# A change to a kernel

A Trainium2 kernel in raw Bass. Each change is traced through the code before it is run; then its result is given, and at the end why.

## The inputs

From the reference program:

~~~python
D_MODEL = 1024
BATCH = 1
SEQ = 256
DEPTH = 2
CHUNK = 64
EPS = 1e-6
HEAD_DIM = 64
ATTN_WIDTH = D_MODEL // 2
ATTN_HEADS = ATTN_WIDTH // HEAD_DIM
ROPE_DIM = HEAD_DIM // 4
ROPE_THETA = 500000.0
IDX_HEADS = 4
IDX_DIM = 64
IDX_SCALE = (IDX_DIM ** -0.5) * (IDX_HEADS ** -0.5)
TOPK_MAX = 256
QBLOCK = 64
CONV_WIDTH = D_MODEL // 2
CONV_GROUPS = 8
CONV_K = 3
N_BRANCH = 2
MLP_HIDDEN = 4 * D_MODEL
PROJ_SIZES = (ATTN_WIDTH, ATTN_WIDTH, ATTN_WIDTH, IDX_HEADS * IDX_DIM, IDX_DIM, IDX_HEADS,
              CONV_WIDTH, CONV_WIDTH, CONV_WIDTH, N_BRANCH * D_MODEL)
IN_COLS = sum(PROJ_SIZES)
DEPTH_2 = 1
N_HEADS_A = 8
N_KV_A = 2
GROUP_A = N_HEADS_A // N_KV_A
N_HEADS_B = 8
WINDOW = 128
WIN_BLOCK = 128
T5_BUCKETS = 32
T5_MAX_DIST = 128
GRID_W = 64
NA_ROWS = 8
NA_COLS = 16
PEER_HEADS = 8
PEER_KEYS = 128
N_EXPERTS = PEER_KEYS * PEER_KEYS
PEER_QDIM = 256
PEER_HALF = PEER_QDIM // 2
PEER_TOPK = 16
PEER_CHUNK = 128
NEG = -1e30
W_QA = N_HEADS_A * HEAD_DIM
def setup_inputs(seed=0):
    out = dict(first_inputs(seed))
    for name, value in second_inputs(seed + 1).items():
        if name != "x":
            out[name + "_2"] = value
    return out
def setup_inputs(seed=0):
    import zlib
    import numpy as np
    out = dict(_drawn_inputs(seed))
    spreads = {}
    factors = {'norm1_g_2': 4.387,
     'sink_a_2': 64.0,
     'out_norm_a_2': 58.667,
     'out_norm_b_2': 51.328,
     'final_g_2': 23.235,
     'norm2_g_2': 13.419}
    for name, (base, spread) in spreads.items():
        noise = np.random.default_rng([zlib.crc32(name.encode()), seed]).standard_normal(out[name].shape)
        drawn = base * np.exp(spread * noise) if base else spread * noise
        out[name] = __import__('jax').numpy.asarray(drawn.astype(out[name].dtype))
    for name, factor in factors.items():
        out[name] = (out[name] * factor).astype(out[name].dtype)
    return out
~~~

## The kernel

This version passes the check below. Parts that the changes do not touch are left out, as marked.

~~~python
import math
import numpy as np
from contextlib import ExitStack
import concourse.bass as bass
from concourse import mybir
F32 = mybir.dt.float32
F32R = mybir.dt.float32r
U32 = mybir.dt.uint32
ALU = mybir.AluOpType
ACT = mybir.ActivationFunctionType
AX = mybir.AxisListType
ENG = mybir.EngineType
P = 128
T, D = 256, 1024
NT, KD = T // P, D // P
# ... lines 16 to 23 left out
HID = 4 * D
# ... lines 25 to 53 left out
class Line:
    def __init__(self, eng, sem):
        self.eng, self.sem, self.n, self.seen = eng, sem, 0, {}
    def wait(self, *marks):
        for mark in marks:
            if mark is None:
                continue
            sem, value = mark
            if isinstance(value, int):
                if self.seen.get(sem.name, 0) >= value:
                    continue
                self.seen[sem.name] = value
            self.eng.wait_ge(sem, value)
    def done(self, instruction):
        instruction.then_inc(self.sem, 1)
        self.n += 1
        return self.sem, self.n
    def go(self, marks, method, *args, **kw):
        self.wait(*marks)
        return self.done(method(*args, **kw))
    def restart(self):
        self.n, self.seen = 0, {}
def build(nc, stream, x_in, gains2, gain_cols, conv_w, w_ada, b_ada, c_cols, kept_in, rope_in, na_mask_in,
          t5_in, t5_hot, rpb_pad, sinks, sub_keys, gain_out, out):
    ctx = ExitStack()
    with ctx:
        def sb(c, name, shape, dt=F32):
            return c.enter_context(nc.sbuf_tensor(name, shape, dt))
        def sem(name):
            return ctx.enter_context(nc.semaphore(name))
        t5_dram = nc.dram_tensor("t5_by_distance", [1, H * T5_W], F32, kind="Internal").ap()
        t5_rows = nc.dram_tensor("t5_rows", [P, H * T5_W], F32, kind="Internal").ap()
        rpb_rows = nc.dram_tensor("rpb_rows", [GRID_W, H * NA_DR * P], F32, kind="Internal").ap()
        x_dram = nc.dram_tensor("x_parked", [NT, P, D], F32, kind="Internal").ap()
        ada_dram = nc.dram_tensor("ada_rows", [ADA_GROUPS, D], F32, kind="Internal").ap()
        raw = sb(ctx, "raw", [P, RING, PIECE])
        w_hi = sb(ctx, "w_hi", [P, RING, PIECE], F32R)
        w_lo = sb(ctx, "w_lo", [P, RING, PIECE], F32R)
        sb(ctx, "gap_before_u", [P, U_SHIFT])
        u_hi = sb(ctx, "u_hi", [P, KD, T], F32R)
        u_lo = sb(ctx, "u_lo", [P, KD, T], F32R)
        sb(ctx, "gap_behind_u", [P, U_REST])
        a_hi = sb(ctx, "a_hi", [P, 2, T], F32R)
        a_lo = sb(ctx, "a_lo", [P, 2, T], F32R)
        kept = sb(ctx, "kept", [P, 2 * P + PT + 2 * LAYERS * KD])
        ident, iota, iota16 = kept[:, 0:P], kept[:, P:2 * P], kept[:, 2 * P:2 * P + PT]
        gains = kept[:, 2 * P + PT:].rearrange("p (g k) -> p g k", g=2 * LAYERS)
# ... lines 101 to 106 stand in the diff
        bank = [ctx.enter_context(nc.psum_tensor(f"bank{i}", [P, 512], F32)) for i in range(8)]
        landed = [sem(f"landed{i}") for i in range(RING)]
        s_hi = sem("s_hi")
        s_split = sem("s_split")
        s_used = sem("s_used")
        s_relu = sem("s_relu")
        s_act = sem("s_act")
        s_kept, s_cw, s_rope, s_c = (sem(n) for n in (
            "s_kept", "s_cw", "s_rope", "s_c"))
        s_t5, s_t5w, s_t5b, s_na, s_gain2, s_sink, s_naw, s_sk = (sem(n) for n in (
            "s_t5", "s_t5w", "s_t5b", "s_na", "s_gain2", "s_sink", "s_naw", "s_sk"))
        s_wada = [sem(f"s_wada{i}") for i in range(ADA_RING)]
        s_biased = sem("s_ada_biased")
        s_ada = sem("s_ada")
        s_ahi, s_alo = sem("s_ada_hi"), sem("s_ada_lo")
        s_asum = sem("s_ada_sum")
        s_row = sem("s_ada_row")
        s_stored = sem("s_ada_stored")
        s_free = sem("s_ada_row_free")
        s_ada1, s_ada2 = sem("s_ada_norm1"), sem("s_ada_rest")
        s_x = [sem(f"s_x{i}") for i in range(2 * NT)]
        s_t5r = sem("s_t5r")
        s_t5c = sem("s_t5c")
        s_park, s_back, s_out = sem("s_park"), sem("s_back"), sem("s_out")
        s_z = sem("s_z")
        s_chain = sem("s_chain")
        s_eq = sem("s_eq")
        s_hs = sem("s_hs")
        s_g = sem("s_g")
        s_m = sem("s_m")
        s_kept_g = sem("s_kept_g")
        s_mu = sem("s_mu")
        s_ah = sem("s_ah")
        s_al = sem("s_al")
# ... lines 141 to 147 stand in the diff
        bank_marks = [[None, None], [None, None]]
        def dyn(k):
            return at["quads"] * k
        def split_hi(c):
            s = c % RING
            nc.scalar.wait_ge(landed[s], dyn(16) + 16 * (c // RING + 1))
            if c >= RING:
                nc.scalar.wait_ge(s_used, dyn(RING) + (c - RING + 1))
            nc.scalar.activation(w_hi[:, s, :], raw[:, s, :], ACT.Copy).then_inc(s_hi, 1)
        def split_lo(c):
            s = c % RING
            nc.vector.wait_ge(s_hi, dyn(RING) + (c + 1))
            nc.vector.tensor_tensor(w_lo[:, s, :], raw[:, s, :], w_hi[:, s, :].bitcast(F32),
                                    ALU.subtract).then_inc(s_split, 1)
        def split(c):
            split_hi(c)
            split_lo(c)
        def next_piece(last=False):
            c = at["piece"]
            at["piece"] = c + 1
            if not last:
                split(c + AHEAD)
            nc.tensor.wait_ge(s_split, dyn(RING) + (c + 1))
            return c % RING
        def used(instruction):
            instruction.then_inc(s_used, 1)
# ... lines 174 to 199 left out
        def piece_a(o, lhs, ks, width, first, final, banks=()):
            s = next_piece()
            for j, k in enumerate(ks):
                for tt in range(NT):
# ... lines 204 to 206 left out
                    for n in range(width // 512):
                        col = j * width + n * 512
# ... lines 209 to 211 left out
                        if last and width == D:
                            bank_marks[tt][n] = PE.done(i) if tt + n < NT else None
            m = used(i)
            if final and width == D:
# ... lines 216 to 220 left out
        norm_late, junk_mark, got_sums = [], [None], [None]
# ... lines 222 to 226 left out
                M.matmul(bank[b][:, :], one_r[:, 0:1].to_broadcast([P, P]), one_r[:, 0:1].to_broadcast([P, 512]),
                         start=True, stop=True, skip_group_check=True)
        def transposes(b, sources, marks):
            take(b)
            PE.wait(*marks)
            for j, src in enumerate(sources):
                i = M.transpose(bank[b][:, j * P:(j + 1) * P], src, ident)
            return PE.done(i)
        def split_bank(src, hi, lo, mark, extra=()):
            m = AC.go((mark, *extra), S.activation, hi, src, ACT.Copy)
            return VE.go((m, mark), V.tensor_tensor, lo, src, hi.bitcast(F32), ALU.subtract), m
        def root(ss, n, m, width=1):
            v, minus_half, y, t = (ss[:, j, 0:n] for j in (1, 2, 3, 4))
            guess = ROOT_GUESS + 0.5 * math.log2(width) * 2 ** 23
            m1 = VE.go((m,), V.tensor_scalar, y.bitcast(U32), v.bitcast(U32), -0.5, guess, ALU.mult, ALU.add)
            m = VE.go((m,), V.tensor_scalar, minus_half, v, -0.5 / width, None, ALU.mult)
            VE.wait(m1)
            marks = [m] * n
            for _ in range(3):
                for i in range(n):
                    c = slice(i, i + 1)
                    marks[i] = VE.go((marks[i],), V.scalar_tensor_tensor, t[:, c], y[:, c], minus_half[:, c], y[:, c],
                                     ALU.mult, ALU.mult)
                for i in range(n):
                    c = slice(i, i + 1)
# ... lines 252 to 257 stand in the diff
                m = AC.go((marks[tt][n], junk_mark[0]), S.activation, junk, src[:, tt, cols], ACT.Square,
# ... lines 259 to 267 stand in the diff
            if scale is None:
                m = VE.go((bank_marks[tt][n],), V.tensor_tensor, cols, cols, bank[b][:, :], ALU.add)
            else:
                m = VE.go((bank_marks[tt][n], scale[1]), V.scalar_tensor_tensor, cols, bank[b][:, :],
                          scale[0][:, tt:tt + 1], cols, ALU.mult, ALU.add)
            free[b] = (m,)
            return m
        def held_pieces(count, lhs, acc, steps, whole=False, ahead=True):
            c = at["piece"]
            next_piece(not ahead)
            at["piece"] += count - 1
            for tt in range(NT):
                for n in range(2):
                    cols = slice(n * 512, (n + 1) * 512)
                    for j in range(count):
                        if tt == n == 0 and j:
                            nc.tensor.wait_ge(s_split, dyn(RING) + (c + j + 1))
                        s = (c + j) % RING
                        i = mm3(acc[tt][n], *lhs(j, tt), w_hi[:, s, cols], w_lo[:, s, cols],
                                whole and j == 0, j == count - 1)
                        if tt + n == NT:
                            i.then_inc(s_used, 1)
                    bank_marks[tt][n] = PE.done(i) if tt + n < NT else (s_used, dyn(RING) + (c + count))
                    next(steps, None)
            return list(range(c + AHEAD + 1, c + AHEAD + count))
        def added_and_turned(count, lhs, acc, x, gain, first_bank, scale=None):
            marks, turned, ready = [[None, None], [None, None]], {}, []
            turn_bank = (first_bank, 9 - first_bank, 6, 7, 0, 1, 2, 3)
            def turn(k, tt):
                if tt == 0:
                    take(turn_bank[k])
                PE.wait(marks[tt][k // 4], (s_kept, 16))
                i = M.transpose(bank[turn_bank[k]][:, tt * P:(tt + 1) * P], x[:, tt, k * P:(k + 1) * P], ident)
                if tt == NT - 1:
                    turned[k] = PE.done(i)
            def lower(k):
                src = bank[turn_bank[k]][:, 0:T]
                m1 = AC.go((turned[k],), S.activation, u_hi[:, k, :], src, ACT.Copy, scale=gain[:, k:k + 1])
# ... lines 306 to 309 left out
            def steps():
                marks[0][0] = add_chunk(x, 0, 0, scale)
                yield
                marks[0][1] = add_chunk(x, 0, 1, scale)
                squares(x, space_junk, 5, marks, 0)
                yield
                marks[1][0] = add_chunk(x, 1, 0, scale)
# ... lines 317 to 319 left out
                marks[1][1] = add_chunk(x, 1, 1, scale)
# ... lines 321 to 336 left out
            return ready, marks
# ... lines 338 to 343 left out
        def attention(tt, nk, q, k, v, bias, bias_mark, buf, o, marks, pairs, sink=None):
            p, pt = buf["p"], buf["pt"]
            mx, nm, sm, ri, es = (buf["rows"][:, j, :] for j in range(5))
            for hp in range(H // 2):
                sbank = buf["score_banks"][hp]
                take(sbank)
                PE.wait(*marks)
# ... lines 351 to 353 left out
                m = PE.done(i)
# ... lines 355 to 369 left out
            if sink is not None:
                e_m = AC.go((m,), S.activation, es, es, ACT.Exp)
            for h in range(H):
                m1 = AC.go((m,), S.activation, p[:, h, 0:nk], p[:, h, 0:nk], ACT.Exp,
# ... lines 374 to 383 left out
            for kt in range(nk // P):
                for g in range(2):
# ... lines 386 to 392 left out
                    else:
                        e1 = AC.go((t, buf.get("pt_free")), S.activation, dst, src, ACT.Copy)
# ... lines 395 to 407 left out
            t = PE.done(i)
# ... lines 409 to 414 left out
            buf["done"] = m
# ... lines 416 to 421 left out
        ph1 = ctx.enter_context(ExitStack())
        x = sb(ph1, "x", [P, NT, D])
        xn = sb(ph1, "xn", [P, NT, D])
        space = sb(ph1, "space", [P, 4, D])
# ... lines 426 to 431 left out
        gains_b = sb(ph1, "gains_b", [P, 2, D])
        gate1 = sb(ph1, "gate1", [P, D])
        gcol = sb(ph1, "gcol", [P, 2, KD])
        acol = sb(ph1, "acol", [P, 4, KD])
        st2, sst = sb(ph1, "st2", [P, 6, NT]), sb(ph1, "sst", [P, 2, 6, NT])
# ... lines 437 to 483 left out
        G.wait_ge(s_x[1], 16)
        G.dma_start(hot, t5_hot).then_inc(s_t5, 16)
        G.dma_start(t5, t5_in).then_inc(s_t5, 16)
        G.dma_start(c_col, c_cols).then_inc(s_c, 16)
        G.dma_start(rope_t[:, :, :].rearrange("p a n -> p (a n)"), rope_in).then_inc(s_rope, 16)
        G.dma_start(cw_all[:, :, :], conv_w).then_inc(s_cw, 16)
        nc.vector.memset(prod[:, :, 0:TAPS - 1], 0.0)
        G.wait_ge(s_t5c, 1)
        G.dma_start(t5_dram.rearrange("a (h n) -> (a h) n", h=H), t5_row).then_inc(s_t5w, 16)
        def after_piece(n):
            G.wait_ge(s_used, n)
        G.wait_ge(s_t5w, 16)
        for j in range(8):
            after_piece(20 + 2 * j)
            n = GRID_W // 8
            G.dma_start(rpb_rows[j * n:(j + 1) * n], rpb_pad.partition_broadcast(n).rearrange(
                "p a n -> p (a n)")).then_inc(s_naw, 16)
        for j in range(8):
            after_piece(20 + 2 * (8 + j))
            n = P // 8
            G.dma_start(t5_rows[j * n:(j + 1) * n], t5_dram.partition_broadcast(n).rearrange(
                "p a n -> p (a n)")).then_inc(s_t5r, 16)
        def after_tile(n):
            G.wait_ge(s_relu, n)
        def load_ada(layer, n):
            k = layer * ADA_PER_LAYER * KD + n
            if k >= ADA_RING:
                G.wait_ge(s_ada, k - ADA_RING + 1)
            G.dma_start(ada_raw[:, n % ADA_RING, :], w_ada[k]).then_inc(s_wada[n % ADA_RING], 16)
        def start_ada(layer):
            after_tile(layer * KH + 1)
        def store_ada(g):
            G.wait_ge(s_row, g + 1)
            G.dma_start(ada_dram[g:g + 1, :], ada_row).then_inc(s_stored, 16)
            G.wait_ge(s_stored, 16 * (g + 1))
            G.dma_start(ada_dram[g:g + 1, :], b_ada[g:g + 1, :], accum_op=ALU.add).then_inc(s_biased, 16)
            G.sem_inc(s_free, 1)
        G.sem_inc(s_free, 1)
        start_ada(0)
        for g in range(ADA_PER_LAYER):
            for k in range(KD):
                load_ada(0, g * KD + k)
            if g:
                store_ada(g - 1)
# ... lines 528 to 533 stand in the diff
        keep_clock(4, 20)
        split_hi(0)
        split_lo(0)
        u_ready = []
        for k, b in enumerate((5, 0, 1, 2, 3, 6, 7, 4)):
            i = transposes(b, [x[:, tt, k * P:(k + 1) * P] for tt in range(NT)], (*x_marks[0], *x_marks[1], (s_kept, 16)))
            m1 = AC.go((i, (s_kept, 16)), S.activation, u_hi[:, k, :], bank[b][:, 0:T], ACT.Copy,
                       scale=first_gain[:, k:k + 1])
            m = VE.go((m1, i, (s_kept, 16)), V.scalar_tensor_tensor, u_lo[:, k, :], bank[b][:, 0:T],
                      first_gain[:, k:k + 1], u_hi[:, k, :].bitcast(F32), ALU.mult, ALU.subtract)
            free[b] = (m1, m)
            u_ready.append((m1, m))
        for c in range(1, AHEAD):
            split(c)
        for tt in range(NT):
            got_sums[0] = squares(x, space_junk, 5, x_marks, tt)
        for layer in range(LAYERS):
            U = (u_hi, u_lo)
            got = {}
            def main_part():
                plan = [("iq", iqT, 0, 2), ("ik", ikT, 0, 1), ("k", kT, 0, 2), ("k", kT, 2, 2),
                        ("q", qT, 0, 2), ("q", qT, 2, 2)]
                for n, (name, dst, f, parts) in enumerate(plan):
                    b = 5 - n % 2
                    take(b)
# ... lines 559 to 562 left out
                    if name == "ik":
                        m = AC.go((m,), S.activation, ikT[0:DH + 32, :], bank[b][0:DH + 32, 0:T], ACT.Copy)
                    else:
                        m = AC.go((m,), S.activation, dst[:, f:f + 2, :].rearrange("p a n -> p (a n)"), bank[b][:, :],
# ... lines 567 to 576 left out
                for tt in range(NT):
                    mv = AC.go((m, got["rm"]), S.activation, v_sb[:, tt, :], bank[tt][:, :], ACT.Copy,
# ... lines 579 to 582 left out
                for f in (0, 2):
                    for name in ("cC", "ch"):
# ... lines 585 to 589 left out
                        if name == "cC":
                            mc = AC.go((m, got.get("prod")), S.activation, cc[:, 0, :], bank[b][:, :], ACT.Copy)
# ... lines 592 to 622 left out
                def sigmoid_part(f, m):
                    got["gate"] = AC.go((m,), S.activation, gate[:, f:f + 2, :], gate[:, f:f + 2, :], ACT.Tanh,
                                        scale=0.5)
                for f in range(0, 2 * KD, 2):
# ... lines 627 to 639 left out
                    if layer == 0 and f == 0:
                        mc = AC.go(((s_c, 16),), S.activation, c_tmp[:, 0, :], c_col, ACT.Tanh, scale=0.5)
# ... lines 642 to 667 left out
            def side_part():
                m = token_roots(got_sums[0])
                VE.go((m,), V.tensor_copy, rm[:, 0, :], st[:, 3, :])
                VE.go((m,), V.scalar_tensor_tensor, rm[:, 1, :], st[:, 3, :], DH ** -0.5 * IH ** -0.5, st[:, 3, :],
                      ALU.mult, ALU.mult)
                got["rm"] = VE.go((m,), V.tensor_scalar, rm[:, 2, :], st[:, 3, :], DH ** -0.5, None, ALU.mult)
# ... lines 674 to 685 left out
                t = PE.done(i)
                m = AC.go((t, got_sums[0]), S.activation, R, bank[6][:, 0:T], ACT.Copy)
# ... lines 688 to 698 left out
                t = got["iw"] = PE.done(i)
                for tt in range(NT):
                    iw_m = AC.go((t, got["rm"]), S.activation, iw[:, tt, :], bank[6][:, tt * 32:tt * 32 + IH],
# ... lines 702 to 708 left out
                for tt in range(NT):
# ... lines 710 to 721 left out
                    t = PE.done(i)
                    sc = score[:, tt, 0:nk]
                    for j in range(2):
                        m = AC.go((t, got["rot", 0], got["rot", 1]), S.activation, rot[:, j, 0:2 * nk],
# ... lines 726 to 765 left out
                for tt in range(NT):
# ... lines 767 to 776 left out
                    t = transposes(7, [o_sb[:, tt, k * P:(k + 1) * P] for k in range(KW)],
                                   (buf["done"],))
# ... lines 779 to 788 left out
            def split_merged(g):
                src = cc[:, g % 2, :].rearrange("p (a n) -> p a n", a=2)
                hi, lo = u_hi[:, 2 * g:2 * g + 2, :], u_lo[:, 2 * g:2 * g + 2, :]
                m1 = AC.go((merged[g], u_read), S.activation, hi, src, ACT.Copy, scale=0.5)
# ... lines 793 to 819 left out
            for k in range(KD - held):
                PE.wait(*u_marks[k // 2])
                piece_a(acc, U, (k,), D, k == 0, False)
# ... lines 823 to 895 left out
            got_sums[0] = squares(x, space_junk, 5, x_sums, 1)
            m = token_roots(got_sums[0])
            m = VE.go((m,), V.tensor_tensor, rm[:, 3, :], st[:, 3, :], st[:, 3, :], ALU.mult)
# ... lines 899 to 937 left out
            if layer < LAYERS - 1:
                u_ready, x_sums = added_and_turned(*last_downs, x, gains[:, layer + 1, :], 5, mlp_scale)
                got_sums[0] = squares(x, space_junk, 5, x_sums, 1)
# ... lines 941 to 955 left out
        G.wait_ge(s_naw, 16 * 8)
        G.wait_ge(s_t5r, 16 * 8)
        start_ada(LAYERS - 1)
        G.dma_start(gcol[:, :, :], gain_cols).then_inc(s_gain2, 16)
        row = H * NA_DR * P
        def load_bias_b(half, h):
            G.dma_start(
# ... lines 963 to 965 left out
        def load_column(j, g, done):
            G.dma_start(acol[:, j, :], ada_dram[g:g + 1, :].rearrange("a (k p) -> p (a k)", p=P),
                        allow_slow_non_contiguous=True).then_inc(done, 16)
        G.wait_ge(s_biased, 16 * ADA_PER_LAYER)
        for j in range(2):
            load_column(j, j, s_ada1)
        for n in range(ADA_PER_LAYER * KD):
            load_ada(LAYERS - 1, n)
            if n == 6:
                G.dma_start(na_mask[:, :], na_mask_in).then_inc(s_na, 16)
                G.dma_start(sink[:, :], sinks.partition_broadcast(P)).then_inc(s_sink, 16)
            if n >= 8:
                load_bias_b((n - 8) // H, (n - 8) % H)
            if n == KD + 3:
                G.dma_start(bias_a[:, :, :], bass.AP(tensor=t5_rows.tensor, offset=P - 1,
                                                     ap=[[H * T5_W - 1, P], [T5_W, H], [1, BIAS_W]])
                            ).then_inc(s_t5b, 16)
            if n == 2 * KD + 3:
                G.dma_start(gains_b[:, :, :], gains2.partition_broadcast(P)).then_inc(s_gain2, 16)
# ... lines 985 to 987 left out
        G.wait_ge(s_biased, 16 * ADA_GROUPS)
        G.dma_start(gate1[:, :], ada_dram[2:3, :].partition_broadcast(P).rearrange(
# ... lines 990 to 998 left out
        def diagonals(r):
            for tt in range(NT):
                m = VE.go((r, (s_kept, 16)), V.tensor_scalar, diag[:, tt, :], ident, st[:, 3, tt:tt + 1], None, ALU.mult)
                got["diag", tt] = m
        def modulated_to_u(src, marks, scaled, j, on_act):
# ... lines 1004 to 1010 left out
            for k, (b, col) in enumerate(place):
                if col == 0:
                    take(b)
                for tt in range(NT):
                    PE.wait(got["diag", tt], *marks[tt])
                    i = M.matmul(bank[b][:, col + tt * P:col + (tt + 1) * P], src[:, tt, k * P:(k + 1) * P],
                                 diag[:, tt, :], start=True, stop=True, skip_group_check=True)
                turned.append(PE.done(i))
            for k, (b, col) in enumerate(place):
# ... lines 1020 to 1022 left out
                if k % 2 == on_act:
                    m = AC.go((i, scaled, *old, *marks_b), S.activation, hT[:, k % 4, :], tile,
# ... lines 1025 to 1028 left out
                m1 = AC.go((m,), S.activation, u_hi[:, k, :], hT[:, k % 4, :], ACT.Copy)
# ... lines 1030 to 1044 left out
            x_marks[tt][n] = add_chunk(x, tt, n, mlp_scale)
            g_marks[tt][n] = VE.go((x_marks[tt][n], (s_gain2, 32)), V.tensor_tensor, xn[:, tt, cols],
                                   x[:, tt, cols], gains_b[:, 0, cols], ALU.mult)
        def sums():
            for tt in range(NT):
                for n in range(2):
                    sum_of(tt, n)
                    square_of(x, 5, x_marks, tt, n)
                    if tt + n < NT:
                        square_of(xn, 7, g_marks, tt, n)
                    yield
        def square_of(src, row, marks, tt, n):
            cols = slice(n * 512, (n + 1) * 512)
            junk_mark[0] = AC.go((marks[tt][n], junk_mark[0]), S.activation, space_lo[0], src[:, tt, cols], ACT.Square,
                                 accum_out=st[:, row + n, tt:tt + 1])
            return junk_mark[0]
        splits = held_pieces(*last_downs, sums())
        take(5)
        keep_clock(5, 25)
        m = VE.go((g_marks[1][1],), V.scalar_tensor_tensor, space_lo[1], xn[:, 1, 512:], 1.0, xn[:, 1, 512:],
                  ALU.mult, ALU.mult, accum_out=st[:, 8, 1:2])
        VE.wait(m, junk_mark[0])
        m1 = VE.go((m,), V.tensor_tensor, st[:, 0, :], st[:, 5, :], st[:, 6, :], ALU.add)
        m = VE.go((m,), V.tensor_tensor, st[:, 9, :], st[:, 7, :], st[:, 8, :], ALU.add)
        m1 = VE.go((m1,), V.tensor_scalar, st2[:, 1, :], st[:, 0, :], 1.0 / D, EPS, ALU.mult, ALU.add)
        m = VE.go((m,), V.tensor_scalar, st[:, 4, :], st[:, 9, :], 1.0 / D, None, ALU.mult)
# ... lines 1071 to 1077 stand in the diff
        split_lo(splits[1])
        U = (u_hi, u_lo)
        def own_scale(tt, r):
            got["r1", tt] = VE.go((r, *g_marks[tt]), V.scalar_tensor_tensor, x[:, tt, :], x[:, tt, :],
                                  st2[:, 3, tt:tt + 1], gains_b[:, 0, :], ALU.mult, ALU.mult)
        def masked(n):
            c = BIAS_W // GRID_W
            bb = bias_b[:, 2 * n:2 * n + 2, :].rearrange("p h (q c) -> p (h q) c", c=GRID_W)
            got["bias_b"] = VE.go(((s_na, 16 * (1 + 2 * H)),), V.tensor_tensor, bb, bb,
                                  na_mask[:, :].unsqueeze(1).to_broadcast([P, 2 * c, GRID_W]), ALU.add)
        bufs = [{**buf, "score_banks": (0, 1), "turn_banks": (6, 0)},
                {"p": p2, "pt": xn[:, :, :].rearrange("p t (h n) -> p t h n", h=H), "rows": rows2,
                 "score_banks": (2, 3), "turn_banks": (7, 2)}]
        def unit(tt, kind, q, k, v, bias, bias_mark, o, ready, order, turn_banks, out_bank, limit=None):
            own = bufs[tt]
            p, pt = own["p"], own["pt"]
            mx, nm, sm, ri, es = (own["rows"][:, j, :] for j in range(5))
            for hp, heads in enumerate(order):
                sbank = own["score_banks"][hp % 2]
                take(sbank)
                PE.wait(*(got[name] for name in ready[hp]))
                for e, h in enumerate(range(H)[heads]):
                    i = M.matmul(bank[sbank][:, e * T:(e + 1) * T], q(h), k(h), start=True, stop=True,
                                 skip_group_check=True)
                m = PE.done(i)
                m = VE.go((m, *bias_mark, own.get("p_free")), V.scalar_tensor_tensor, p[:, heads, :],
# ... lines 1104 to 1116 left out
            for h in range(H):
                m1 = AC.go((m,), S.activation, p[:, h, :], p[:, h, :], ACT.Exp, bias=nm[:, h:h + 1],
# ... lines 1119 to 1121 left out
            if limit is not None:
                e_m = AC.go((e_m,), S.activation, es, es, ACT.Exp)
# ... lines 1124 to 1128 left out
            marks = []
            for kt in range(NT):
                for g in range(2):
# ... lines 1132 to 1137 left out
                    else:
                        m = AC.go((i, own.get("pt_free")), S.activation, dst, src, ACT.Copy)
                    free[b] = (m,)
                    marks.append(m)
# ... lines 1142 to 1145 left out
            PE.wait(*marks, got[("vat", "vb")[kind]])
            for h in range(H):
# ... lines 1148 to 1150 left out
                if kind and tt and h == H // 2 - 1:
                    yield
            i = PE.done(i)
# ... lines 1154 to 1158 left out
            got["squares", kind, tt] = AC.go((m,), S.activation, junk[:, tt, :], o, ACT.Square,
                                             accum_out=sst[:, kind, 0, tt:tt + 1])
            yield
            cols = slice(kind * W, (kind + 1) * W)
            og_m = VE.go((m, got["r", kind, tt], own.get("og_free")), V.scalar_tensor_tensor, og[:, tt, :], o,
                         sst[:, kind, 3, tt:tt + 1], gains_b[:, 1, cols], ALU.mult, ALU.mult)
# ... lines 1165 to 1169 left out
            m2, m1 = split_bank(bank[b][:, :].rearrange("p (k n) -> p k n", k=KW),
                                mx_hi[:, kind * KW:(kind + 1) * KW, rows],
                                mx_lo[:, kind * KW:(kind + 1) * KW, rows], i)
            free[b] = (m1, m2)
            got["mixed", kind, tt] = (m1, m2)
# ... lines 1175 to 1191 left out
        def turned_va():
# ... lines 1193 to 1196 left out
            i = PE.done(i)
# ... lines 1198 to 1200 left out
        def evicted(b, dst, n, m):
            m = AC.go((m,), S.activation, dst, bank[b][:, 0:n], ACT.Copy)
            free[b] = (m,)
            return m
        def project():
# ... lines 1206 to 1218 left out
            take(5)
            m = piece_b([bank[5][:, 0:T]], *U)
            got["va"] = evicted(5, vaT[:, :], T, m)
            yield
            for f in range(KW):
                b = 4 + f % 2
                take(b)
                piece_b([bank[b][:, 0:T]], *U)
                yield
                m = piece_b([bank[b][:, T:2 * T]], *U)
                AC.go((m,), S.activation, kT[:, f, :], bank[b][:, 0:T], ACT.Copy)
                m = AC.go((m,), S.activation, qbT[:, f, :], bank[b][:, T:2 * T], ACT.Copy)
                free[b] = (m,)
                got["qb", f] = m
                yield
            for g in range(KD // 2):
                m = piece_a([[bank[4][:, :]], [bank[5][:, :]]], U, (2 * g, 2 * g + 1), 512,
                            g == 0, g == KD // 2 - 1, (4, 5) if g == 0 else ())
                if g < KD // 2 - 1:
                    yield
            for tt in range(NT):
                mv = AC.go((m,), S.activation, v_sb[:, tt, :], bank[4 + tt][:, :], ACT.Copy)
                free[4 + tt] = (mv,)
            got["vb"] = mv
            yield
        def branch_scales(kind, tiles):
# ... lines 1245 to 1251 stand in the diff
            rows, cols = slice(tt * P, (tt + 1) * P), slice(n * 512, (n + 1) * 512)
            return mm3(bank[2 * tt + n][:, :], mx_hi[:, k, rows], mx_lo[:, k, rows], w_hi[:, s, cols], w_lo[:, s, cols],
                       k == 0, k == KD - 1)
        def add_out(tt, n):
            cols = slice(n * 512, (n + 1) * 512)
            b = 2 * tt + n
            m = VE.go((got["out", tt, n], ada_rest, got.get(("hT", n))), V.tensor_tensor, added[:, n, :], bank[b][:, :],
                      gate1[:, cols], ALU.mult)
            free[b] = (m,)
            m = VE.go((m, got["r1", tt]), V.tensor_tensor, x[:, tt, cols], x[:, tt, cols], added[:, n, :], ALU.add)
            got["hT", n] = m
            x_marks[tt][n] = m
        added = hT[:, :, :].rearrange("p (n a) m -> p n (a m)", n=2)
        main, a0, a1, b0, b1 = project(), unit_a(0), unit_a(1), unit_b(0), unit_b(1)
        beside = {3: (a0,), 4: (a1,), 5: (a0,), 6: (a1, a0), 7: (a0, a1), 8: (a1,), 9: (a0,),
                  10: (a1, a0), 11: (a1, a0), 12: (a1, b0), 13: (a0, a1), 14: (a0, a1, b0), 15: (b1, b0),
                  16: (b1,), 17: (b0, b1)}
        for n, _ in enumerate(main):
            if n == 6:
                turned_va()
# ... lines 1272 to 1278 stand in the diff
                branch_scales(0, slice(0, NT))
            for u in beside.get(n, ()):
                next(u, None)
        for u in (a0, a1):
            run(u)
        acc_banks()
        for tt in range(NT):
            PE.wait(*got["mixed", 0, tt])
        for k, side in enumerate(((b0,), (b1,), (b0, b1))):
            s = next_piece()
            for tt in range(NT):
                for n in range(2):
                    i = out_part(s, k, tt, n)
            used(i)
            for u in side:
                next(u)
        s = next_piece()
        for n in range(2):
            out_part(s, KW - 1, 0, n)
        next(b0)
        next(b1)
        for n in range(2):
            i = out_part(s, KW - 1, 1, n)
        used(i)
        branch_scales(1, slice(0, 1))
        next(b0)
# ... lines 1305 to 1318 left out
        got["out", 0, 0] = PE.done(i)
        add_out(0, 0)
        for j in range(KW):
            if j == KW // 2:
                run(b1)
                square_of(x, 5, x_marks, 0, 0)
            i = out_part(slot[j], KW + j, 0, 1)
        got["out", 0, 1] = PE.done(i)
        add_out(0, 1)
        square_of(x, 5, x_marks, 0, 1)
        PE.wait(*got["mixed", 1, 1])
        for j in range(KW // 2):
            for n in range(2):
                i = out_part(slot[j], KW + j, 1, n)
            i.then_inc(s_used, 1)
        at["piece"] = c + KW
        split_hi(c + KW)
        split_lo(c + KW)
        for n in range(2):
            for j in range(KW // 2, KW):
                i = out_part(slot[j], KW + j, 1, n)
                if n:
                    i.then_inc(s_used, 1)
            got["out", 1, n] = (s_used, dyn(RING) + (c + KW)) if n else PE.done(i)
            if not n:
                split_hi(c + KW + 1)
            add_out(1, n)
# ... lines 1346 to 1352 stand in the diff
        h2_ready = modulated_to_u(x, x_marks, scaled, 1, 1)
        split_lo(c + KW + 2)
        ph1.close()
        Z = sb(ctx, "Z", [P, PK * T])
        sel = sb(ctx, "sel", [P, 3, T])
        GROUP = 4
        rows_a = sb(ctx, "rows_a", [P, 2, GROUP, P])
        fresh = sb(ctx, "fresh", [P, 2, T])
        rows_b = [a[:, :, :].rearrange("p a (e n) -> p (a e) n", n=P) for a in (a_hi, a_lo)]
        qhT = Z[:, 0:N_QUERY * T].rearrange("p (f t) -> p f t", t=T)
        skT = Z[:, N_QUERY * T:N_QUERY * (T + PK)].rearrange("p (f n) -> p f n", n=PK)
        at_tail = [PH * SEL_PIECES * T]
        def tail(n):
            at_tail[0] += n
            assert at_tail[0] <= PK * T
            return Z[:, at_tail[0] - n:at_tail[0]]
        scores = tail(PH * 4 * PK).rearrange("p (h n) -> p h n", h=PH)
        hs, hs2, cand, cand2, eq = tail(512), tail(512), tail(512), tail(512), tail(512)
        val = tail(64).rearrange("p (a n) -> p a n", a=4)
        idx = tail(64).rearrange("p (a n) -> p a n", a=4)
        idxf = tail(64).rearrange("p (t s n) -> p t s n", t=2, s=2)
        pick = tail(64).rearrange("p (a n) -> p a n", a=2)
        pick_hl, pick_f = tail(64), tail(64)
        best = tail(NT * P).rearrange("p (t n) -> p t n", t=NT)
        rowcol = tail(2 * NT * P).rearrange("p (s t n) -> p s t n", s=2, t=NT)
        smx = tail(2 * NT * PH).rearrange("p (a n) -> p a n", a=2)
        AC.wait((s_park, 16))
# ... lines 1380 to 1382 left out
        for f in range(2):
            m = AC.go((pair[f],), S.activation, qhT[:, f, :], bank[4 + f][:, 0:T], ACT.Copy)
# ... lines 1385 to 1387 left out
        def key_scores(h):
# ... lines 1389 to 1396 left out
            m = VE.go((PE.done(i),), V.tensor_copy, scores[:, h, :], bank[b][:, :])
            free[b] = (m,)
            return m
        for f in range(2, N_QUERY, 2):
# ... lines 1401 to 1404 left out
            m = AC.go((m,), S.activation, qhT[:, f:f + 2, :].rearrange("p a n -> p (a n)"),
# ... lines 1406 to 1415 left out
        CH = Line(nc.vector, s_chain)
# ... lines 1417 to 1495 left out
        def exponentials():
# ... lines 1497 to 1499 left out
            got["exp"] = AC.go((m,), S.activation, best.rearrange("p t n -> p (t n)"), cand[:, 0:NT * P], ACT.Exp)
        shares = best.rearrange("p t (h k) -> p (t h) k", k=PT)
        def weigh():
# ... lines 1503 to 1513 left out
            t = PE.done(i)
# ... lines 1515 to 1523 left out
        scores_read = VE.done(V.memset(rows_a[:, 0, 0, 0:1], 0.0))
        AC.wait(scores_read)
# ... lines 1526 to 1528 left out
        AC.wait(got["sel"])
# ... lines 1530 to 1560 left out
        def map_of(g, tiles):
            return bank[6 + g % 2][:, :].rearrange("p (t j) -> p j t", t=GROUP)[:, tiles, :]
# ... lines 1563 to 1622 left out
        def apply_last(tiles):
            V.wait_ge(s_g, groups)
            zt = by_tile[:, tiles, tokens(groups - 1)]
            V.tensor_tensor(zt, zt, map_of(groups - 1, tiles), ALU.mult).then_inc(s_m, 1)
# ... lines 1627 to 1630 left out
        def weighted(q, tile, read, hi=a_hi, lo=a_lo):
# ... lines 1632 to 1661 left out
        xr = Z[:, 0:NT * D].rearrange("p (t n) -> p t n", t=NT)
        g2, gf = Z[:, NT * D:(NT + 1) * D], Z[:, (NT + 1) * D:(NT + 2) * D]
        yo = Z[:, (NT + 2) * D:(2 * NT + 2) * D].rearrange("p (t n) -> p t n", t=NT)
        S.dma_start(xr, x_dram.rearrange("t p d -> p t d")).then_inc(s_back, 16)
        S.wait_ge(s_biased, 16 * ADA_GROUPS)
        S.dma_start(g2, ada_dram[ADA_GROUPS - 1:ADA_GROUPS, :].partition_broadcast(P).rearrange("p a n -> p (a n)")).then_inc(s_back, 16)
        S.dma_start(gf, gain_out.partition_broadcast(P).rearrange("p a n -> p (a n)")).then_inc(s_back, 16)
        expert_down(0, PK - RING)
        for j in range(2):
            weighted(j, PK - 2 + j, None, u_hi, u_lo)
        VE.wait((s_back, 48))
        marks, done = [[None, None], [None, None]], {}
        spare = Z[:, (2 * NT + 2) * D:(2 * NT + 2) * D + 512]
        def ends():
            for tt in range(NT):
                for n in range(2):
                    cols = slice(n * 512, (n + 1) * 512)
                    m = VE.go((bank_marks[tt][n],), V.tensor_tensor, yo[:, tt, cols], bank[2 * tt + n][:, :],
                              g2[:, cols], ALU.mult)
                    m = VE.go((m,), V.tensor_tensor, xr[:, tt, cols], xr[:, tt, cols], yo[:, tt, cols], ALU.add)
                    done["squares"] = AC.go((m, done.get("squares")), S.activation, spare, xr[:, tt, cols], ACT.Square,
                                            accum_out=st[:, 5 + n, tt:tt + 1])
                    marks[tt][n] = VE.go((m,), V.tensor_tensor, yo[:, tt, cols], xr[:, tt, cols], gf[:, cols],
                                         ALU.mult)
                    yield
        tail_tiles = [(a_hi, a_lo, 1), (u_hi, u_lo, 0), (u_hi, u_lo, 1)]
        def last_parts(j, tt):
            M.wait_ge(s_al, PK - 2 + j)
# ... lines 1690 to 1696 stand in the diff
                if n:
                    m1 = AC.go((m, marks[tt][n]), S.activation, yo[:, tt, cols], yo[:, tt, cols], ACT.Copy,
                               scale=st[:, 3, tt:tt + 1])
                else:
                    m1 = VE.go((m, marks[tt][n]), V.tensor_scalar, yo[:, tt, cols], yo[:, tt, cols],
                               st[:, 3, tt:tt + 1], None, ALU.mult)
                nc.sync.wait_ge(*m1)
                nc.sync.dma_start(out[tt * P:(tt + 1) * P, cols], yo[:, tt, cols]).then_inc(s_out, 16)
        nc.sync.wait_ge(s_out, 16 * NT * 2)
def pieces_b(w):
    k, f = w.shape[0] // P, w.shape[1] // P
    return w.reshape(k, P, f, P).transpose(2, 1, 0, 3).reshape(f, P, k * P)
def pieces_b4(w):
    return w.reshape(KW, P, KD // 2, 2, P).transpose(2, 1, 3, 0, 4).reshape(KD // 2, P, PIECE)
def pieces_a(w):
    return w.reshape(-1, P, w.shape[1])
def pieces_v(w):
    return w.reshape(KD // 2, 2, P, W).transpose(0, 2, 1, 3).reshape(KD // 2, P, PIECE)
def interleaved(up, down):
    order = [up[0], up[1]]
    for j in range(KH - 4):
        order += [up[j + 2], down[j]]
    return np.stack(order + [up[KH - 2], up[KH - 1]] + [down[j] for j in range(KH - 4, KH)])
def weight_stream(a):
    parts = []
    cuts = np.cumsum([W, W, W, IH * DH, DH, IH, W, W, W, 2 * D])
    for l in range(LAYERS):
        q, k, v, iq, ik, iw, cb, cc, ch, g = np.split(a["w_in"][l], cuts[:-1], axis=1)
        parts += [pieces_b(iq), pieces_b(np.concatenate([ik, iw, np.zeros((D, P - DH - IH), np.float32)], 1)), pieces_b(k), pieces_b(q), pieces_v(v)]
# ... lines 1726 to 1731 left out
    qa = qa.reshape(D, 2, KW, DH).transpose(0, 2, 1, 3).reshape(D, W)
# ... lines 1733 to 1736 left out
    v = a["v_experts_2"][0].reshape(PK, P, D).transpose(1, 0, 2)
    return np.concatenate(parts + [u, v])
def ada_pieces(a):
    w = a["w_ada_2"][0].reshape(KD, P, ADA_GROUPS, D).transpose(2, 0, 1, 3)
    return w.reshape(ADA_GROUPS * KD, P, D), a["b_ada_2"][0].reshape(ADA_GROUPS, D)
# ... lines 1742 to 1775 left out
def kernel(**inputs):
# ... lines 1777 to 1784 left out
    arrays = {
# ... lines 1786 to 1803 left out
        "gain_out": a["final_g_2"].reshape(1, D),
# ... lines 1805 to 1807 left out
    args = {k: nc.dram_tensor(k, v.shape, F32, kind="ExternalInput").ap() for k, v in arrays.items()}
    out = nc.dram_tensor("out", (T, D), F32, kind="ExternalOutput").ap()
    build(nc, out=out, **args)
    r = run_bass_kernel_spmd(nc, [arrays], core_ids=[0])
    return r.results[0]["out"].reshape(1, T, D)
~~~

## The check

Each version is built for the chip and then run in the instruction-level simulator with its race detector on. The run must end, and the outputs must be finite and agree with the reference within bounds. A version can fail by a data race, a semaphore race, a deadlock, NaN or inf, wrong values, a read of memory that it has not written, or a refusal by the build. The simulator fills memory that was never written with NaN and refuses most reads of bytes that still belong to an earlier tile. The race detector takes semaphore waits and drains, with what follows from them, as order. Queue order serves between TensorE's matmuls and transposes, except in the row-tile case below; on another engine it does not order a compute instruction's write after an earlier compute instruction's read, whatever the distance. It also counts as data races, when nothing orders them, two engines on one PSUM bank and 32-partition quadrant, reads included; two matmuls from different row tiles of one tiling mode into one bank and quadrant; and two Pool instructions in which different Q7 cores both read or both write the same 16 partitions, the cores being counted from each operand's start partition. A wait on an engine's compute instruction covers its earlier compute instructions. Most reads of SBUF or PSUM bytes last written under another tensor's name are refused, padding included.

## Change 1, to the kernel above

~~~diff
--- before.py
+++ after.py
@@ -101,6 +101,7 @@
         first_gain = gains[:, 0, :]
         st = sb(ctx, "st", [P, 10, NT])
         rm = sb(ctx, "rm", [P, 4, NT])
+        exponent = sb(ctx, "exponent", [P, NT])
         c_col, c_tmp = sb(ctx, "c_col", [P, KD]), sb(ctx, "c_tmp", [P, 2, KD])
         one, one_r = sb(ctx, "one", [P, 1]), sb(ctx, "one_r", [P, 1], F32R)
         c_col = c_col[:, :]
@@ -141,7 +142,8 @@
         PE = Line(nc.tensor, sem("s_pe"))
         AC = Line(nc.scalar, sem("s_ac"))
         VE = Line(nc.vector, sem("s_ve"))
-        lines = (PE, AC, VE)
+        PL = Line(nc.gpsimd, sem("s_pl"))
+        lines = (PE, AC, VE, PL)
         compute = bass.OrderedEngineSet([ENG.PE, ENG.Activation, ENG.DVE])
         V, S, M, G = nc.vector, nc.scalar, nc.tensor, nc.gpsimd
         at = {"piece": 0, "quads": 0}
@@ -252,6 +254,11 @@
                     marks[i] = VE.go((marks[i],), V.scalar_tensor_tensor, y[:, c], t[:, c], 1.5, y[:, c],
                                      ALU.add, ALU.mult)
             return marks[n - 1]
+        def power_root(ss, n, m, width=1):
+            m = PL.go((m,), G.tensor_tensor, ss[:, 3, 0:n], ss[:, 1, 0:n], exponent[:, 0:n], ALU.pow)
+            if width > 1:
+                m = PL.go((m,), G.tensor_scalar, ss[:, 3, 0:n], ss[:, 3, 0:n], math.sqrt(width), None, ALU.mult)
+            return m
         def squares(src, junk, row, marks, tt):
             for n in range(2):
                 cols = slice(n * 512, (n + 1) * 512)
@@ -259,9 +266,9 @@
                           accum_out=st[:, row + n, tt:tt + 1])
                 junk_mark[0] = m
             return m
-        def token_roots(m):
+        def token_roots(m, of=None):
             m = VE.go((m,), V.scalar_tensor_tensor, st[:, 1, :], st[:, 5, :], D * EPS, st[:, 6, :], ALU.add, ALU.add)
-            return root(st, NT, m, D)
+            return (of or root)(st, NT, m, D)
         def add_chunk(x, tt, n, scale=None):
             b = 2 * tt + n
             cols = x[:, tt, n * 512:(n + 1) * 512]
@@ -528,6 +535,7 @@
         store_ada(ADA_PER_LAYER - 1)
         x_marks = [[(s_x[tt], 16)] * 2 for tt in range(NT)]
         space_junk = work[:, :, :].rearrange("p a n -> p (a n)")
+        VE.done(V.memset(exponent[:, :], -0.5))
         ones = VE.go((), V.memset, one[:, :], 1.0)
         ones = VE.go((ones,), V.tensor_copy, one_r[:, :], one[:, :])
         PE.wait(ones)
@@ -1071,7 +1079,7 @@
         m = VE.go((m, m1), V.scalar_tensor_tensor, st[:, 1, :], st2[:, 1, :], EPS, st[:, 4, :],
                   ALU.mult, ALU.add)
         mean_mark = m1
-        diagonals(root(st, NT, m))
+        diagonals(power_root(st, NT, m))
         split_hi(splits[0]), split_hi(splits[1])
         split_lo(splits[0])
         h_ready = modulated_to_u(xn, g_marks, scaled, 0, 0)
@@ -1245,7 +1253,7 @@
             marks = [got["squares", kind, tt] for tt in range(NT)[tiles]]
             m = VE.go(marks, V.tensor_scalar, sst[:, kind, 1, tiles], sst[:, kind, 0, tiles], 1.0 / W, EPS,
                       ALU.mult, ALU.add)
-            m = root(sst[:, kind, :, tiles], len(marks), m)
+            m = power_root(sst[:, kind, :, tiles], len(marks), m)
             for tt in range(NT)[tiles]:
                 got["r", kind, tt] = m
         def out_part(s, k, tt, n):
@@ -1272,7 +1280,7 @@
             if n < 4:
                 masked(n)
             if n == 4:
-                r1_mark = root(st2, NT, mean_mark)
+                r1_mark = power_root(st2, NT, mean_mark)
             if n in (5, 6):
                 own_scale(n - 5, r1_mark)
             if n == 13:
@@ -1346,7 +1354,7 @@
             square_of(x, 5, x_marks, 1, n)
         take(5)
         keep_clock(5, 20)
-        diagonals(token_roots(junk_mark[0]))
+        diagonals(token_roots(junk_mark[0], power_root))
         split_lo(c + KW + 1)
         S.dma_start(x_dram.rearrange("t p d -> p t d"), x[:, :, :]).then_inc(s_park, 16)
         split_hi(c + KW + 2)
@@ -1690,7 +1698,7 @@
             return [a[:, tail_tiles[j][2], tt * P:(tt + 1) * P] for a in tail_tiles[j][0:2]]
         held_pieces(3, last_parts, acc, ends(), ahead=False)
         assert at["piece"] == N_PIECES, (at["piece"], N_PIECES)
-        m = token_roots(done["squares"])
+        m = token_roots(done["squares"], power_root)
         for tt in range(NT):
             for n in range(2):
                 cols = slice(n * 512, (n + 1) * 512)
~~~

### Trace

**Step 1. The hunks in order.**
- `exponent`, SBUF [P, 2] fp32, 8 bytes a partition.
- `PL = Line(nc.gpsimd, sem("s_pl"))`, one more semaphore, and `lines = (PE, AC, VE, PL)`. `compute` stays PE, Activation, DVE.
- `power_root`: a Pool `tensor_tensor` with `ALU.pow` on rows 1 and 3, then an optional Pool `tensor_scalar`.
- `token_roots` gains `of`, default `root`.
- A Vector memset sets `exponent` to -0.5.
- First `diagonals`: `st`, n = 2.
- `branch_scales`: `sst[:, kind, :, tiles]`, n = 2, or 1 for the split calls.
- `r1_mark`: `st2`.
- Second `diagonals`: `st`, width D.
- The last norm: `st`, width D, after the experts.

**Step 2. Does the new formula give the old value?** `root` forms `minus_half = -0.5 / width * v` and iterates `y = y * (1.5 + y*y*minus_half)`, whose fixed point is (v / width)^-0.5. `power_root` computes v^-0.5 and multiplies by `math.sqrt(width)`, which is 32 for D = 1024. These are equal. For width 1 the `if width > 1` skips the product, and v^-0.5 is the old fixed point. In `token_roots`, v is st5 + D·EPS + st6, so it is positive. The first `diagonals` site adds `st2` row 1 times EPS to its argument. The values agree.

**Step 3. Shapes and operands.** `ss[:, 3, 0:n]`, `ss[:, 1, 0:n]` and `exponent[:, 0:n]` are all [128, n]. For `slice(0, 1)` the view has one column, and `len(marks)` is 1. All operands are SBUF, so the Trainium skill's PSUM page, which bars Pool from PSUM, is not touched. All start at partition 0, so each core reads its own 16 partitions. The skill does not say whether Pool takes `pow`; nothing printed refuses it.

**Step 4. Who writes `exponent` before the first read?** `VE.done(V.memset(exponent[:, :], -0.5))` is the only writer, placed before the layers. Each `power_root` first waits for a later VE mark, and a wait on an engine's compute instruction covers its earlier compute instructions. That orders the memset, provided the wait really waits for that mark. The tensor lives in `ctx`, so `ph1.close()` does not release it.

**Step 5. Write to row 3 against earlier readers.** At the first `diagonals`, older readers of `st[:, 3, :]` are Vector instructions such as the `rm` copies. Those are earlier on Vector than mark m. At the second, the readers are the two `diag` products, also Vector and earlier than the `token_roots` sum. Rows 3 of `st2` and `sst` have no earlier reader printed. The final readers, in the output loop, come after the new mark. Rows 2 and 4 are no longer written as scratch, and no printed line at the changed sites reads them afterwards.

**Step 6. The two Pool instructions with width D.** The second reads row 3, which the first wrote. Its `PL.go((m,), ...)` waits on `s_pl` for the first, so the order is explicit. The same cores serve the same partitions.

**Step 7. Pool port and queue position.** Pool calls are emitted behind all printed phase-1 DMAs, up to `G.wait_ge(s_biased, 16 * ADA_GROUPS)` and the `gate1` load. Can that wait need something behind the first root? `s_biased` comes from `store_ada`, which waits on `s_row`. The last group's ada loads start at `after_tile((LAYERS - 1) * KH + 1)`, inside the last MLP, and `g1`-type users come later. The producer lines of `s_row` are left out. Those printed give no cycle: the Vector wait for the first root stands after the layer loop. Lines 990 to 998 are left out.

**Step 8. What does membership in `lines` mean?** `Line.restart` sets `self.n, self.seen = 0, {}`. A restart of the Python count makes sense only with the semaphore itself brought back to zero; otherwise later marks would already be met. `lines` groups exactly the Line objects, and `compute` stands next to it as the engine set. `dyn(k)` and `isinstance(value, int)` point to hardware loops in which values are register expressions. The loop and clear lines are left out, so their place cannot be named.

**Step 9. Is Pool held at such a restart?** `compute = bass.OrderedEngineSet([ENG.PE, ENG.Activation, ENG.DVE])` is unchanged, and Pool is not in it. Until this change Pool waited only on separate counters: `s_used`, `s_relu`, `s_ada`, `s_row`, `s_stored`, `s_biased`, `s_t5c` and the DMA ones. None is a Line semaphore. Now `PL.wait` issues `G.wait_ge(s_ve, n)`.

Example with a restart between two roots: before it `s_ve` stands in the hundreds, and the next root's mark is a small number, since n began again at 0. Pool finishes the earlier root and its queue moves straight to the next wait. PE, Activation and Vector have yet to pass their meeting. `s_ve >= small` is true from the old increments, so the wait passes too early. If Pool arrives later, the new increments meet it. The same wait can thus be met by different increments, and the clear is not ordered with it.

**Step 10. Which roots are exposed?** The last one is the most exposed: Pool reaches its wait after the second `diagonals`, while the whole expert part (lines 1563 to 1622 left out) lies before its producer on Vector. The first is exposed as well if the MLP loop restarts after `s_biased` is complete. After a false pass Pool would read `st[:, 1, :]` and write `st[:, 3, :]` beside Vector's accesses, a data race that follows. Adding `PL` to `lines` orders nothing for the Pool queue. If no restart lies after the first Pool wait becomes reachable, this suspicion has no effect.

**Step 11. Weighing.** Arithmetic, shapes, initialization and buffer reuse close. What stays open is a Pool wait on `s_ve` across a restart that only three engines share. No printed line closes it, and no printed line places the restart either, so the forecast remains uncertain. The first fault expected is a semaphore race on `s_ve`, with a data race on `st` rows 1 and 3 behind it. A refusal of `pow` is less likely.

Verdict before the run: it fails with a semaphore race (chance of passing: 46 in 100).

### Result

The version passed the check.

## Why change 1 passed

A near version read memory that it had not written, or went out of bounds:

~~~text
RuntimeError: Attempt to read data for sbuf tensor minus_half (id: 22) accessed memory that's uninitialized
~~~

From that version to this one:

~~~diff
--- before.py
+++ after.py
@@ -102,4 +102,5 @@
         st = sb(ctx, "st", [P, 10, NT])
         rm = sb(ctx, "rm", [P, 4, NT])
+        exponent = sb(ctx, "exponent", [P, NT])
         c_col, c_tmp = sb(ctx, "c_col", [P, KD]), sb(ctx, "c_tmp", [P, 2, KD])
         one, one_r = sb(ctx, "one", [P, 1]), sb(ctx, "one_r", [P, 1], F32R)
@@ -144,5 +145,4 @@
         PL = Line(nc.gpsimd, sem("s_pl"))
         lines = (PE, AC, VE, PL)
-        minus_half = sb(ctx, "minus_half", [P, 2])
         compute = bass.OrderedEngineSet([ENG.PE, ENG.Activation, ENG.DVE])
         V, S, M, G = nc.vector, nc.scalar, nc.tensor, nc.gpsimd
@@ -256,5 +256,8 @@
             return marks[n - 1]
         def power_root(ss, n, m, width=1):
-            return PL.go((m,), G.tensor_tensor, ss[:, 3, 0:n], ss[:, 1, 0:n], minus_half[:, 0:n], ALU.pow)
+            m = PL.go((m,), G.tensor_tensor, ss[:, 3, 0:n], ss[:, 1, 0:n], exponent[:, 0:n], ALU.pow)
+            if width > 1:
+                m = PL.go((m,), G.tensor_scalar, ss[:, 3, 0:n], ss[:, 3, 0:n], math.sqrt(width), None, ALU.mult)
+            return m
         def squares(src, junk, row, marks, tt):
             for n in range(2):
@@ -533,4 +536,5 @@
         x_marks = [[(s_x[tt], 16)] * 2 for tt in range(NT)]
         space_junk = work[:, :, :].rearrange("p a n -> p (a n)")
+        VE.done(V.memset(exponent[:, :], -0.5))
         ones = VE.go((), V.memset, one[:, :], 1.0)
         ones = VE.go((ones,), V.tensor_copy, one_r[:, :], one[:, :])
~~~

The easiest place to break was the new operand of the Pool power. `power_root` reads `exponent[:, 0:n]`, and the only writer is `VE.done(V.memset(exponent[:, :], -0.5))`, which covers both columns. It stands ahead of every Vector mark that a root waits for: each call runs `PL.go((m,), ...)` with a later VE mark, and the check counts a wait on an engine's compute instruction as covering its earlier compute instructions. The tensor is allocated in `ctx`, so `ph1.close()` does not release it.

The near version allocated `minus_half = sb(ctx, "minus_half", [P, 2])`, read it in the same operand, and in the lines that differ has no memset. Its message, "sbuf tensor minus_half ... uninitialized", names that tensor. The deciding rule, that a read of unwritten memory is refused, comes from the check and the message.

The near version also dropped the width. The root for D = 1024 would then be v^-0.5, short by a factor of 32. Here `math.sqrt(width)` restores it, and the product waits on the Pool power through its own mark. That the missing factor alone would fail was not run. The pass shows the simulator accepts `ALU.pow` on Pool and meets no race on `s_ve`; for the chip it settles neither.

The trace in hindsight. Steps 9 and 10 went wrong. Step 8 has one slip as well: it says that `lines` groups exactly the Line objects, but `CH = Line(nc.vector, s_chain)` is a Line outside it. Step 9 says "PE, Activation and Vector have yet to pass their meeting", assuming a restart between two Pool roots. The printed code points the other way. The first `power_root` stands after `for layer in range(LAYERS):`. From there to the end, the printed calls follow one another in plain Python. Marks made in one place are used much later, as `mean_mark` is at `n == 4`, and none of the printed lines there calls `restart`. If the lines left out there hold no restart either, a Pool wait behind the first root cannot be met by increments from before a restart. For the first root, step 10 asks whether a restart in the MLP loop could follow the completion of `s_biased`; those lines are left out, and only the pass speaks to it. Step 10 stated that condition, "If no restart lies after the first Pool wait", yet the forecast chose the other side without a line for it.

Step 7's "`g1`-type users" names nothing printed. Step 4 found the real risk and closed it correctly.

To carry over. When a computation moves to another engine with a new constant operand, find the write of that constant and the wait that orders it before the first read, and check that any scale the old routine took is still applied. Forecast a race across a semaphore restart only where a printed line places the restart between the waits concerned.
